# A change to a kernel

A Trainium2 kernel in raw Bass. Each change is traced through the code before it is run; then its result is given, and at the end why.

## The inputs

From the reference program:

~~~python
D_MODEL = 1024
BATCH = 1
SEQ = 256
DEPTH = 1
RNN_WIDTH = 512
RNN_BLOCKS = 8
RNN_BLOCK = RNN_WIDTH // RNN_BLOCKS
RNN_CONV = 4
RG_C = 8.0
NSA_HEADS = 8
NSA_KV_HEADS = 2
HEAD_DIM = 64
NSA_GROUP = NSA_HEADS // NSA_KV_HEADS
NSA_WIDTH = NSA_HEADS * HEAD_DIM
KV_WIDTH = NSA_KV_HEADS * HEAD_DIM
N_NSA_BRANCHES = 3
CMP_LEN = 32
CMP_STRIDE = 16
CMP_HIDDEN = 128
SEL_LEN = 64
SEL_TOPK = 16
WINDOW = 512
Q_BLOCK = 128
SC_WIDTH = 512
SC_CONV = 3
N_MIXERS = 3
N_GROUPS = 4
EXPERTS_PER_GROUP = 8
N_EXPERTS = N_GROUPS * EXPERTS_PER_GROUP
EXPERT_HIDDEN = 256
TOPK_IN_GROUP = 2
IN_SPLITS = (RNN_WIDTH, RNN_WIDTH, NSA_WIDTH) + (KV_WIDTH,) * 6 + (NSA_HEADS * N_NSA_BRANCHES,) + (SC_WIDTH,) * 3 + (N_MIXERS * D_MODEL,)
IN_WIDTH = sum(IN_SPLITS)
RMS_EPS = 1e-6
NEG_INF = -1e30
FORCE_SCORE = 1e6
kernel_name = 'hybrid_rglru_nsa_shortconv_hmoe'
~~~

The reference program's inputs, by name, type and shape:

~~~text
x: float32 [1, 256, 1024]
mix_norm: float32 [1, 1024]
w_in: float32 [1, 1024, 6936]
rnn_conv_w: float32 [1, 4, 512]
rnn_conv_b: float32 [1, 512]
rg_wa: float32 [1, 8, 64, 64]
rg_ba: float32 [1, 8, 64]
rg_wx: float32 [1, 8, 64, 64]
rg_bx: float32 [1, 8, 64]
rg_lambda: float32 [1, 512]
cmp_pe: float32 [1, 2, 32, 64]
cmp_w1: float32 [1, 2, 2048, 128]
cmp_b1: float32 [1, 2, 128]
cmp_w2: float32 [1, 2, 128, 64]
cmp_b2: float32 [1, 2, 64]
q_norm: float32 [1, 64]
k_norm: float32 [1, 3, 64]
sc_conv_w: float32 [1, 3, 512]
w_rnn_out: float32 [1, 512, 1024]
w_nsa_out: float32 [1, 512, 1024]
w_sc_out: float32 [1, 512, 1024]
w_out: float32 [1, 1024, 1024]
ffn_norm: float32 [1, 1024]
router_group_w: float32 [1, 1024, 4]
router_group_b: float32 [1, 4]
router_expert_w: float32 [1, 1024, 32]
router_expert_b: float32 [1, 32]
exp_w_gate: float32 [1, 32, 1024, 256]
exp_w_up: float32 [1, 32, 1024, 256]
exp_w_down: float32 [1, 32, 256, 1024]
~~~

## The kernel

This version passes the check below. Parts that the changes do not touch are left out, as marked.

~~~python
from contextlib import ExitStack
import numpy as np
import concourse.bass as bass
from concourse import mybir
fp32 = mybir.dt.float32
i32 = mybir.dt.int32
ALU = mybir.AluOpType
ACT = mybir.ActivationFunctionType
AX = mybir.AxisListType
P = 128
S, D = 256, 1024
TT = S // P
KD = D // P
W4 = 512
CT = W4 // P
HD = 64
HEADS, GROUPS = 8, 2
HG = HEADS // GROUPS
NCMP, CL, CS = 15, 32, 16
LP = CL // 2
RNN_TAPS, SC_TAPS = 4, 3
NEG = -1e30
EPS = 1e-6
E, EG = 32, 4
NG = E // EG
F = 256
SLOTS = 32
MAXR = S // SLOTS
RING = 6
SLOT = 4096
CB = 512
C_RX, C_RY, C_Q, C_KC, C_KSL, C_KWN, C_SB, C_SC, C_SH, C_MG = (
    0, 512, 1024, 1536, 1792, 2048, 2328, 2840, 3352, 3864)
KVA = C_KWN - C_KC
KVB = C_SB - C_KWN
BR = (0, 2, 1)
LOADS = (["q", "kva", "kvb", "rx", "cmp", "ry", "sb", "sc", "sh"]
         + [f"{x}{b}" for b in BR for x in ("ga", "gb", "w")] + ["wo0", "wo1"])
LI = {n: i for i, n in enumerate(LOADS)}
UNITS = [(0, 0), (1, 0), (0, 1), (1, 1)]
def fills_of_unit(u):
    tt = UNITS[u][1]
    return [f"pt{u}_{br}{sb}" for br in range(2) for sb in range(tt + 1)] + [f"ptc{u}", f"o{u}"]
FILLS = (["par"] + [f"xT{i}" for i in range(4)] + ["q0", "q1", "kvs", "kc", "vc", "kvw0", "kvw1", "rx0", "rx1",
         "qT0", "qT1", "kTs", "kTw", "hid", "ry0", "ry1", "cmp2", "r0", "r1", "i0", "i1", "kcT",
         "sb0", "sb1", "Sc0", "Sc1", "sc0", "sc1"] + fills_of_unit(0) + ["sh0", "sh1"] + fills_of_unit(1)
         + ["ga0_0", "ga0_1"] + fills_of_unit(2) + ["gb0_0", "gb0_1"] + fills_of_unit(3)
         + [f"p0_{i}" for i in range(4)]
         + [f"{x}{b}_{i}" for b in BR[1:] for x, m in (("ga", 2), ("gb", 2), ("p", 4)) for i in range(m)]
         + [f"mT{i}" for i in range(4)] + [f"wo{i}" for i in range(4)]
         + ["x2T0", "x2T1", "rl0", "x2T2", "x2T3", "rl1", "pos"])
FI = {n: i for i, n in enumerate(FILLS)}
LAST_USE = {"q": "q1", "kva": "vc", "kvb": "kvw1", "rx": "rx1", "cmp": "hid", "ry": "ry1", "sb": "sb1", "sc": "sc1",
            "sh": "sh1", "wo0": "wo3", "wo1": "wo3"}
for _b in BR:
    LAST_USE.update({f"ga{_b}": f"ga{_b}_1", f"gb{_b}": f"gb{_b}_1", f"w{_b}": f"p{_b}_3"})
ROWS, _at = {}, 0
for _n, _k in (("cw", 16), ("cb", 4), ("sw", 12), ("ba", 4), ("bx", 4), ("lam", 4), ("b1", 2), ("qn", 1),
               ("kn", 3), ("pe", 32)):
    ROWS[_n] = _at
    _at += _k
NROWS = _at
KR = 36
def trunk(nc, x, mix_norm, w_in, rnn_conv_w, rnn_conv_b, rg_wa, rg_ba, rg_wx, rg_bx, rg_lambda,
# ... lines 65 to 69 left out
    with ctx:
        def sb(name, shape, dt=fp32):
            return ctx.enter_context(nc.sbuf_tensor(name, shape, dt))
        def sem(name):
            return ctx.enter_context(nc.semaphore(name))
        ring = sb("ring", [P, RING, SLOT])
        xT = sb("xT", [P, KD, S])
        tok = sb("tok", [P, TT, D])
        yT = sb("yT", [P, 3, CT, S])
        gate = sb("gate", [P, 4, CB])
        pcol = sb("pcol", [P, NROWS])
        ident = sb("ident", [P, P])
# ... lines 82 to 94 left out
        small = sb("small", [P, P])
# ... lines 96 to 98 left out
        a_att = sb("a_att", [P, 9216 + 320])
        def part(area, at, shape):
            n = int(np.prod(shape))
            v = area[:, at:at + n]
            names = "abcd"[:len(shape)]
            return v.rearrange(f"p ({' '.join(names)}) -> p {' '.join(names)}", **dict(zip(names, shape)))
        CTS = CT * S
# ... lines 106 to 108 left out
        ig = part(a_rnn, 3 * CTS + 16, (CT, S))
        rr = part(a_rnn, 4 * CTS + 16, (CT, S))
        root = part(a_rnn, 0, (CT, S))
        zp = part(a_sc, 0, (CT, S + 4))
        scc = part(a_sc, CTS + 16, (CT, S))
        q_sb = part(a_att, 0, (TT, W4))
        kvs = part(a_att, 1024, (TT, 256))
        kvw = part(a_att, 1536, (TT, 256))
        qT = part(a_att, 2048, (CT, S))
        kT = part(a_att, 3072, (2, GROUPS, S))
        s_sb = part(a_att, 4096, (2, HG, S))
        pT = part(a_att, 6144, (2, TT, HG, P))
        pTc = part(a_att, 8192, (P,))
        pc = part(a_att, 8320, (TT, HEADS, 32))
        cmpT = part(a_att, 8832, (GROUPS, 16))
        kcd = part(a_att, 8864, (GROUPS, P))
        ngs = part(a_att, 9120, (TT, 24))
        coef = part(a_att, 9168, (4, 16))
        l_sb = part(a_att, 9232, (2, HG))
        nm = part(a_att, 9240, (2, HG))
        ssq = part(a_att, 9248, (TT, 12))
        sq12 = part(a_att, 9280, (TT, 12))
        prow = part(a_att, 4096, (P,))
        kcv = part(a_att, 4096, (2, GROUPS, S))
        sqs = part(a_att, 5120, (TT, W4))
        kd = part(a_att, 5120, (2, TT, GROUPS, P))
        cx = part(a_att, 6144, (2, LP, GROUPS * NCMP))
        hid = part(a_att, 7104, (2, GROUPS * NCMP))
        kc_sb = part(a_att, 7168, (GROUPS, HD))
        kc_sq = part(a_att, 7296, (GROUPS, HD))
        vbd = tok[:, 0, 0:GROUPS * HG * HD].rearrange("p (g h d) -> p g h d", g=GROUPS, h=HG)
        gain = part(a_sc, CTS + 16, (D,))
        x1 = part(a_rnn, 0, (TT, D))
# ... lines 142 to 155 left out
        psum = ctx.enter_context(nc.psum_tensor("psum", [P, 8, 512], fp32))
        def bank(n):
            return psum[:, FI[n] % 4, :]
        def bank3(n, a, b):
            return bank(n)[:, 0:a * b].rearrange("p (a b) -> p a b", a=a)
        s_ps = [psum[:, b:b + 2, :].rearrange("p a (h s) -> p h a s", h=2) for b in (4, 6)]
        y_ps = psum[:, 0:4, :]
        xo = psum[:, 4:6, :]
        h_ps = psum[:, 6, :]
        t_ps = psum[:, 7, :]
        slot_full = [sem(f"slot_full{i}") for i in range(RING)]
        bank_full = sem("bank_full")
        bank_free = [sem(f"bank_free{i}") for i in range(4)]
        x_loaded = [sem(f"x_loaded{t}") for t in range(TT)]
        gain_loaded, rows_loaded, small_loaded, x_again = map(sem, (
            "gain_loaded", "rows_loaded", "small_loaded", "x_again"))
        consts, pads = sem("consts"), sem("pads")
        dve_chain, act_chain, pool_chain = sem("dve_chain"), sem("act_chain"), sem("pool_chain")
        x_squares, x_mean, x_root, x_normed = map(sem, ("x_squares", "x_mean", "x_root", "x_normed"))
        qk_mean, qk_root, qk_normed = map(sem, ("qk_mean", "qk_root", "qk_normed"))
        lam_ready, lam_exp, lru_scale = map(sem, ("lam_ready", "lam_exp", "lru_scale"))
        u_ready, r_tanh, th_ready, negth_ready, root_ready = map(sem, (
            "u_ready", "r_tanh", "th_ready", "negth_ready", "root_ready"))
        cx_ready, kc_mean, kc_root, kc_normed = map(sem, ("cx_ready", "kc_mean", "kc_root", "kc_normed"))
        sc_shifted, sc_exped, pc_ready = map(sem, ("sc_shifted", "sc_exped", "pc_ready"))
        scores_full, scores_maxed, scores_exped, probs_ready = map(sem, (
            "scores_full", "scores_maxed", "scores_exped", "probs_ready"))
        y_rnn_ready, y_sc_ready, merged_ready = map(sem, ("y_rnn_ready", "y_sc_ready", "merged_ready"))
        x1_ready, x2_squares, x2_mean, x2_root, x2_normed = map(sem, (
            "x1_ready", "x2_squares", "x2_mean", "x2_root", "x2_normed"))
        g_shifted, g_exped, m_shifted, m_exped, picks_ready, rounds_ready = map(sem, (
            "g_shifted", "g_exped", "m_shifted", "m_exped", "picks_ready", "rounds_ready"))
        kpair_done, down_done, gather_done, hotT_done, hT_done, scatter_done = map(sem, (
            "kpair_done", "down_done", "gather_done", "hotT_done", "hT_done", "scatter_done"))
        hot_ready, hotw_ready, silu_done, h_ready, hT_copied, hotT_copied = map(sem, (
            "hot_ready", "hotw_ready", "silu_done", "h_ready", "hT_copied", "hotT_copied"))
        xg_act, xg_dve, o_act, o_dve, y_ready, stored = map(sem, (
            "xg_act", "xg_dve", "o_act", "o_dve", "y_ready", "stored"))
        def copies(name):
            return 2 if name in ("cmp",) else 1
        def slot_count(name):
            i = LI[name]
            return 16 * sum(copies(LOADS[j]) for j in range(i % RING, i + 1, RING))
        NL = len(LOADS)
        MS = [(NL + j) % RING for j in range(RING)]
        MBASE = [16 * sum(copies(LOADS[j]) for j in range(s, NL, RING)) for s in MS]
        def slot(name):
            return ring[:, LI[name] % RING, :]
        def full(eng, name):
            eng.wait_ge(bank_full, FI[name] + 1)
        def freed(ins, name):
            ins.then_inc(bank_free[FI[name] % 4], 1)
        def bc(ap, shape):
            return ap.to_broadcast(shape)
# ... lines 210 to 215 left out
        def _(sp):
            def columns(name, c0, n):
                dst = slot(name)[:, 0:KD * n].rearrange("p (k n) -> p k n", k=KD)
                sp.dma_start(dst, win_v[:, :, c0:c0 + n]).then_inc(slot_full[LI[name] % RING], 16)
            def whole(name, w):
                dst = slot(name)[:, :].rearrange("p (k n) -> p k n", k=CT)
                sp.dma_start(dst, w[0].rearrange("(k p) n -> p k n", p=P)).then_inc(slot_full[LI[name] % RING], 16)
            def reuse(i):
                if i >= RING:
                    full(sp, LAST_USE[LOADS[i - RING]])
            for i, name in enumerate(LOADS):
                reuse(i)
                if name == "q":
                    columns(name, C_Q, CB)
                elif name == "kva":
                    columns(name, C_KC, KVA)
                elif name == "kvb":
                    columns(name, C_KWN, KVB)
                elif name == "cmp":
                    for kv in range(2):
                        dst = slot(name)[:, kv * LP * P:(kv + 1) * LP * P].rearrange("p (l n) -> p l n", l=LP)
                        sp.dma_start(dst, cmp_w1[0, kv].rearrange("(l p) n -> p l n", p=P)
                                     ).then_inc(slot_full[i % RING], 16)
                elif name in ("rx", "ry", "sb", "sc", "sh"):
# ... lines 240 to 242 left out
                elif name[0:2] == "wo":
                    dst = slot(name)[:, :].rearrange("p (k n) -> p k n", k=KD)
                    sp.dma_start(dst, w_out[0].rearrange("(k p) n -> p k n", p=P)[:, :, int(name[2]) * CB:][:, :, 0:CB]
                                 ).then_inc(slot_full[i % RING], 16)
                else:
                    whole(name, (w_rnn_out, w_nsa_out, w_sc_out)[int(name[1])])
            def experts(g, j):
                s = MS[j]
                if j < 4:
                    dst = ring[:, s, :].rearrange("p (m e n) -> p m e n", m=2, e=EG)
                    for m, w in enumerate((wg_v, wu_v)):
                        src = w[g][:, :, j * 2 * F:(j + 1) * 2 * F] if isinstance(g, int) else \
                            w[bass.ds(g, 1), :, :, j * 2 * F:(j + 1) * 2 * F].rearrange("g p e n -> p (g e) n")
                        sp.dma_start(dst[:, m], src).then_inc(slot_full[s], 16)
                else:
                    dst = ring[:, s, :].rearrange("p (e c n) -> p e c n", e=EG, c=2)
                    for c in range(2):
                        lo = (j - 4) * CB
                        src = wd_v[g][:, :, c, lo:lo + CB] if isinstance(g, int) else \
                            wd_v[bass.ds(g, 1), :, :, c, lo:lo + CB].rearrange("g p e n -> p (g e) n")
                        sp.dma_start(dst[:, :, c, :], src).then_inc(slot_full[s], 16)
            for j in range(6):
                reuse(NL + j)
                experts(0, j)
            def regroup(g, it):
                for j in range(6):
                    if j < 4:
                        sp.wait_ge(kpair_done, it * 4 + (j - 3))
                    else:
                        sp.wait_ge(down_done, it * 2 + (j - 5))
                    experts(g, j)
            with sp.Fori(1, NG) as g:
                regroup(g, g)
            sp.wait_ge(rounds_ready, 1)
            nr = sp.value_load(nrounds[0:1, 0:1], min_val=1, max_val=MAXR)
            with sp.If(nr > 1):
                with sp.Fori(1, nr) as r:
                    with sp.Fori(0, NG) as g:
                        regroup(g, r * NG + g)
            sp.end_ifs()
            for i in range(4):
                sp.wait_ge(y_ready, i + 1)
                t, hf = i // 2, i % 2
                sp.dma_start(out[0, t * P:(t + 1) * P, hf * CB:(hf + 1) * CB], y_sb[:, t, hf * CB:(hf + 1) * CB]
                             ).then_inc(stored, 16)
            sp.wait_ge(stored, 64)
        @block.gpsimd
        def _(pool):
            g = nc.gpsimd
            n = [0]
            def step(ins):
                n[0] += 1
                ins.then_inc(pool_chain, 1)
            def settle():
                pool.wait_ge(pool_chain, n[0])
            step(g.memset(prow[:], 0.0))
            step(g.memset(ident[:], 0.0))
            step(g.memset(tri[:], 1.0))
            step(g.memset(cmask[:], 0.0))
            step(g.memset(nmask[:], 0.0))
            step(g.memset(ngany[:], 1.0))
            settle()
            def rows(name, src, c0=0, c1=P):
                r = ROWS[name]
                g.dma_start(prow[r:r + src.shape[0], c0:c1], src).then_inc(rows_loaded, 16)
            rows("cw", rnn_conv_w[0].rearrange("a (c p) -> (a c) p", p=P))
            rows("cb", rnn_conv_b.rearrange("a (c p) -> (a c) p", p=P))
            rows("sw", sc_conv_w[0].rearrange("a (c p) -> (a c) p", p=P))
            rows("ba", rg_ba[0].rearrange("(c h) i -> c (h i)", h=2))
            rows("bx", rg_bx[0].rearrange("(c h) i -> c (h i)", h=2))
            rows("lam", rg_lambda.rearrange("a (c p) -> (a c) p", p=P))
            rows("b1", cmp_b1[0])
            for c in (0, HD):
                rows("qn", q_norm, c, c + HD)
                rows("kn", k_norm[0], c, c + HD)
            rows("pe", cmp_pe[0].rearrange("v (l j) d -> (v l) (j d)", j=2))
            step(g.affine_select(out=ident[:], in_=ident[:], compare_op=ALU.not_equal, fill=1.0, base=0,
                                 pattern=[[-1, P]], channel_multiplier=1))
            step(g.affine_select(out=cmask[:, P:], in_=cmask[:, P:], compare_op=ALU.is_ge, fill=NEG, base=0,
                                 pattern=[[-1, P]], channel_multiplier=1))
            step(g.affine_select(out=nmask[:], in_=nmask[:], compare_op=ALU.is_ge, fill=NEG, base=1 - CL,
                                 pattern=[[P, TT], [-CS, NCMP]], channel_multiplier=1))
            step(g.affine_select(out=ngany[:], in_=ngany[:], compare_op=ALU.is_ge, fill=0.0, base=1 - CL,
                                 pattern=[[P, TT]], channel_multiplier=1))
            step(g.affine_select(out=tri[:], in_=tri[:], compare_op=ALU.is_gt, fill=0.0, base=0,
                                 pattern=[[1, P]], channel_multiplier=-1))
            step(g.memset(ones[:], 1.0))
            step(g.iota(iot[:], pattern=[[1, SLOTS]], base=0, channel_multiplier=0, allow_small_or_imprecise_dtypes=True))
            step(g.iota(desc[:], pattern=[[-1, E]], base=E, channel_multiplier=0, allow_small_or_imprecise_dtypes=True))
            step(g.iota(thr[:], pattern=[[SLOTS, MAXR]], base=0, channel_multiplier=0, allow_small_or_imprecise_dtypes=True))
            settle()
            g.memset(rxp[:, :, 0:3], 0.0).then_inc(consts, 1)
            step(g.memset(wbd[:], 0.0))
            settle()
            for i, w in enumerate((rg_wa, rg_wx)):
                for hh in range(2):
# ... lines 339 to 345 left out
            g.dma_start(rb[:, 4:KR], router_expert_b[0].partition_broadcast(P)).then_inc(small_loaded, 16)
            g.memset(zp[:, :, 0:2], 0.0).then_inc(pads, 1)
            full(pool, "xT3")
            g.memset(vbd[:], 0.0).then_inc(pads, 1)
            g.memset(pc[:], 0.0).then_inc(pads, 1)
        N_ROWDMA, N_SMALLDMA = 12, 10
        @block.scalar
        def _(act):
            a = nc.scalar
            for t in range(TT):
                act.dma_start(tok[:, t, :], x[0, t * P:(t + 1) * P, :]).then_inc(x_loaded[t], 16)
            act.dma_start(gain[:], mix_norm[0].partition_broadcast(P)).then_inc(gain_loaded, 16)
            for t in range(TT):
                act.wait_ge(x_loaded[t], 16)
                a.activation(xT[:, 4 * t:4 * t + 4, :].rearrange("p k s -> p (k s)"), tok[:, t, :], ACT.Square,
                             accum_out=small[:, t:t + 1]).then_inc(x_squares, 1)
            act.wait_ge(x_mean, 1)
            a.activation(small[:, 4:6], small[:, 2:4], ACT.Sqrt).then_inc(x_root, 1)
            act.wait_ge(lam_ready, 1)
            a.activation(small[:, 24:28], small[:, 20:24], ACT.Exp).then_inc(lam_exp, 1)
            for i in (0, 2):
                full(act, f"xT{i}")
                freed(a.copy(xT[:, 4 * (i % 2):4 * (i % 2) + 4, (i // 2) * P:(i // 2 + 1) * P],
                             bank3(f"xT{i}", 4, P)), f"xT{i}")
            for t in range(TT):
                full(act, f"q{t}")
                freed(a.copy(q_sb[:, t, :], bank(f"q{t}")), f"q{t}")
            full(act, "kvs")
            freed(a.copy(kvs[:], bank3("kvs", 2, 256)), "kvs")
            for i, name in enumerate(("kc", "vc")):
                full(act, name)
                freed(a.copy(kcv[:, i], bank3(name, 2, S)), name)
            for t in range(TT):
                name = f"kvw{t}"
                full(act, name)
                a.activation(ngs[:, t, :], bank(name)[:, 256:280], ACT.Tanh, scale=0.5)
                freed(a.copy(kvw[:, t, :], bank(name)[:, 0:256]), name)
            act.wait_ge(consts, 1)
            for i in range(2):
                full(act, f"rx{i}")
                freed(a.copy(rxp[:, 2 * i:2 * i + 2, 3:3 + S], bank3(f"rx{i}", 2, S)), f"rx{i}")
            act.wait_ge(qk_mean, 1)
            a.activation(sq12[:], ssq[:], ACT.Sqrt).then_inc(qk_root, 1)
            full(act, "hid")
            for kv in range(2):
                ins = a.activation(hid[:, kv, :], bank("hid")[:, kv * 32:kv * 32 + 30], ACT.Gelu_apprx_tanh,
                                   bias=pcol[:, ROWS["b1"] + kv:ROWS["b1"] + kv + 1])
            freed(ins, "hid")
            for i in range(2):
# ... lines 395 to 397 left out
            a.activation(small[0:NCMP, 70:72], small[0:NCMP, 68:70], ACT.Sqrt).then_inc(kc_root, 1)
            act.wait_ge(lru_scale, 1)
            for gname, dst, col in (("r", rg, 40), ("i", ig, 44)):
                for i in range(2):
                    name = f"{gname}{i}"
# ... lines 403 to 418 left out
            def exps(n):
                tt = UNITS[n][1]
                w = P * (tt + 1)
                for br in range(2):
                    act.wait_ge(scores_maxed, 2 * n + br + 1)
                    for hh in range(HG):
                        ins = a.activation(s_sb[:, br, hh, 0:w], s_sb[:, br, hh, 0:w], ACT.Exp,
                                           bias=nm[:, br, hh:hh + 1], accum_out=l_sb[:, br, hh:hh + 1])
                    ins.then_inc(scores_exped, 1)
            def turned(n):
                tt = UNITS[n][1]
                for sbk in range(tt + 1):
                    name = f"pt{n}_0{sbk}"
                    full(act, name)
                    freed(a.copy(pT[:, 0, sbk], bank3(name, HG, P)), name)
                full(act, f"ptc{n}")
                freed(a.copy(pTc[:], bank(f"ptc{n}")[:, 0:P]), f"ptc{n}")
            def output(n):
                g, tt = UNITS[n]
                full(act, f"o{n}")
                freed(a.copy(yT[:, 1, 2 * g:2 * g + 2, tt * P:(tt + 1) * P], bank3(f"o{n}", 2, P)), f"o{n}")
            exps(0)
            act.wait_ge(sc_shifted, 1)
            a.activation(pc[:, :, :, 0:NCMP], pc[:, :, :, 0:NCMP], ACT.Exp).then_inc(sc_exped, 1)
            for i in range(2):
                full(act, f"sc{i}")
                freed(a.copy(scc[:, 2 * i:2 * i + 2, :], bank3(f"sc{i}", 2, S)), f"sc{i}")
            def gates(b, half):
                if b != BR[0]:
                    last = f"p{BR[BR.index(b) - 1]}_{2 * half + 1}"
                    act.wait_ge(bank_free[FI[last] % 4], FI[last] // 4 + 1)
                for t in range(TT):
                    name = f"g{'ab'[half]}{b}_{t}"
                    full(act, name)
                    freed(a.activation(gate[:, 2 * half + t, :], bank(name), ACT.Tanh, scale=0.5), name)
# ... lines 454 to 486 left out
            act.wait_ge(g_shifted, 1)
            a.activation(rt[:, 1, :, 0:4], rt[:, 0, :, 0:4], ACT.Exp).then_inc(g_exped, 1)
            act.wait_ge(m_shifted, 1)
            a.activation(rs[:, 8, :], rs[:, 7, :], ACT.Exp).then_inc(m_exped, 1)
            act.wait_ge(gather_done, 1)
            a.copy(xg[:, 0:4, :], xo[:, 0, :].rearrange("p (k s) -> p k s", k=4)).then_inc(xg_act, 1)
# ... lines 493 to 504 left out
        def _(dve):
            v = nc.vector
            n = [0]
            last = [None]
            def do(ins):
                n[0] += 1
                ins.then_inc(dve_chain, 1)
                last[0] = (dve_chain, n[0])
            def signal(ins, s, value):
                ins.then_inc(s, 1)
                last[0] = (s, value)
            def free(ins, name):
                freed(ins, name)
                last[0] = (bank_free[FI[name] % 4], FI[name] // 4 + 1)
            def settle():
                dve.wait_ge(*last[0])
            def chain(ins):
                do(ins)
                settle()
            def col(name, i=0, rows=slice(0, P)):
                return pcol[rows, ROWS[name] + i:ROWS[name] + i + 1]
            full(dve, "par")
            free(v.tensor_copy(pcol[:], bank("par")[:, 0:NROWS]), "par")
            dve.wait_ge(x_squares, 2)
            signal(v.tensor_scalar(small[:, 2:4], small[:, 0:2], 1.0 / D, EPS, ALU.mult, ALU.add), x_mean, 1)
            settle()
            lam = pcol[:, ROWS["lam"]:ROWS["lam"] + CT]
            chain(v.tensor_scalar(small[:, 16:20], lam, -1.0, None, ALU.mult))
            signal(v.tensor_tensor(small[:, 20:24], small[:, 16:20], lam, ALU.min), lam_ready, 1)
            do(v.tensor_scalar(small[:, 40:44], pcol[:, ROWS["ba"]:ROWS["ba"] + CT], 0.5, None, ALU.mult))
            do(v.tensor_scalar(small[:, 44:48], pcol[:, ROWS["bx"]:ROWS["bx"] + CT], 0.5, None, ALU.mult))
            do(v.tensor_scalar(small[:, 60:61], col("qn"), HD ** -0.5, None, ALU.mult))
            dve.wait_ge(x_root, 1)
            chain(v.reciprocal(small[:, 6:8], small[:, 4:6]))
            dve.wait_ge(gain_loaded, 16)
            for t in range(TT):
                signal(v.scalar_tensor_tensor(tok[:, t, :], tok[:, t, :], small[:, 6 + t:7 + t], gain[:],
                                              ALU.mult, ALU.mult), x_normed, t + 1)
            dve.wait_ge(lam_exp, 1)
            z, w, w2_, acc = (small[:, c:c + CT] for c in (24, 28, 32, 36))
            chain(v.tensor_scalar(w, z, 2.0, None, ALU.add))
            chain(v.reciprocal(w, w))
            chain(v.tensor_tensor(w, w, z, ALU.mult))
            chain(v.tensor_tensor(w2_, w, w, ALU.mult))
            chain(v.tensor_scalar(acc, w2_, 1.0 / 17, None, ALU.mult))
            for k in (15, 13, 11, 9, 7, 5, 3):
                chain(v.scalar_tensor_tensor(acc, acc, 1.0 / k, w2_, ALU.add, ALU.mult))
            chain(v.scalar_tensor_tensor(acc, acc, 1.0, w, ALU.add, ALU.mult))
            chain(v.tensor_scalar(small[:, 16:20], small[:, 16:20], 0.0, -2.0, ALU.max, ALU.mult))
            signal(v.scalar_tensor_tensor(small[:, 48:52], acc, -4.0, small[:, 16:20], ALU.mult, ALU.add), lru_scale, 1)
            for i in (1, 3):
                full(dve, f"xT{i}")
                free(v.tensor_copy(xT[:, 4 * (i % 2):4 * (i % 2) + 4, (i // 2) * P:(i // 2 + 1) * P],
                                   bank3(f"xT{i}", 4, P)), f"xT{i}")
            def wait_freed(eng, name):
                eng.wait_ge(bank_free[FI[name] % 4], FI[name] // 4 + 1)
            wait_freed(dve, "q1")
            heads = q_sb[:].rearrange("p t (h d) -> p (t h) d", d=HD)
            chain(v.tensor_tensor(sqs[:], q_sb[:], q_sb[:], ALU.mult))
            chain(v.tensor_reduce(ssq[:, :, 0:8], sqs[:].rearrange("p t (h d) -> p t h d", d=HD), AX.X, ALU.add))
            wait_freed(dve, "kvw1")
            for i, kk in enumerate((kvs, kvw)):
                chain(v.tensor_tensor(sqs[:, :, 0:P], kk[:, :, 0:P], kk[:, :, 0:P], ALU.mult))
                chain(v.tensor_reduce(ssq[:, :, 8 + 2 * i:10 + 2 * i],
                                      sqs[:, :, 0:P].rearrange("p t (h d) -> p t h d", d=HD), AX.X, ALU.add))
            signal(v.tensor_scalar(ssq[:], ssq[:], 1.0 / HD, EPS, ALU.mult, ALU.add), qk_mean, 1)
            chain(v.tensor_scalar(ngs[:], ngs[:], 0.5, 0.5, ALU.mult, ALU.add))
            for kv in range(2):
                for j in range(2):
                    r = slice(j * HD, (j + 1) * HD)
                    for hi in range(2):
                        src = kcv[r, kv].rearrange("p g (m l j) -> p j l g m", m=CS, j=2)[:, j, :, :, hi:hi + NCMP]
                        lo = hi * 8
                        pe = pcol[r, ROWS["pe"] + kv * LP + lo:ROWS["pe"] + kv * LP + lo + 8]
                        ins = v.tensor_tensor(
                            cx[r, kv, lo:lo + 8, :].rearrange("p l (g n) -> p l g n", g=GROUPS), src,
                            bc(pe.unsqueeze(2).unsqueeze(3), [HD, 8, GROUPS, NCMP]), ALU.add)
                        if kv == 1 and j == 1 and hi == 1:
                            signal(ins, cx_ready, 1)
                        else:
                            do(ins)
            dve.wait_ge(qk_root, 1)
            chain(v.reciprocal(sq12[:], sq12[:]))
            hv = q_sb[:].rearrange("p t (h d) -> p t h d", d=HD)
            do(v.tensor_tensor(hv, hv, bc(sq12[:, :, 0:HEADS].unsqueeze(3), [P, TT, HEADS, HD]), ALU.mult))
            for br, kk in enumerate((kvs, kvw)):
                for j in range(2):
                    c = HEADS + 2 * br
# ... lines 593 to 599 left out
            for t in range(TT):
                full(dve, f"qT{t}")
                free(v.tensor_scalar(qT[:, :, t * P:(t + 1) * P], bank3(f"qT{t}", CT, P), small[:, 60:61], None,
                                     ALU.mult), f"qT{t}")
            for i, name in enumerate(("kTs", "kTw")):
                full(dve, name)
                free(v.tensor_scalar(kT[:, i], bank3(name, GROUPS, S), col("kn", 1 + i), None, ALU.mult), name)
            wait_freed(dve, "rx1")
            for k in range(RNN_TAPS):
                for ct in range(CT):
                    src = rxp[:, ct, k:k + S]
                    wk = col("cw", k * CT + ct)
                    if k == 0:
                        ins = v.tensor_scalar(u[:, ct, :], src, wk, col("cb", ct), ALU.mult, ALU.add)
                    else:
                        ins = v.scalar_tensor_tensor(u[:, ct, :], src, wk, u[:, ct, :], ALU.mult, ALU.add)
                    if k == RNN_TAPS - 1 and ct == CT - 1:
                        signal(ins, u_ready, 1)
                    else:
                        do(ins)
                settle()
            def maxima(n):
                tt = UNITS[n][1]
                w = P * (tt + 1)
                for br in range(2):
                    dve.wait_ge(scores_full, 2 * n + br + 1)
                    if n:
                        full(dve, f"ptc{n - 1}")
                    chain(v.tensor_tensor(s_sb[:, br].rearrange("p (h a) s -> p h a s", a=2)[:, :, :, 0:w],
                                          s_ps[br][:, :, :, 0:w],
                                          bc(cmask[:, 2 * P - w:2 * P].unsqueeze(1).unsqueeze(1), [P, 2, 2, w]), ALU.add))
                    signal(v.tensor_reduce(nm[:, br, :], s_sb[:, br, :, 0:w], AX.X, ALU.max, negate=True),
                           scores_maxed, 2 * n + br + 1)
            def probs(n):
                g, tt = UNITS[n]
                w = P * (tt + 1)
                for br in range(2):
                    dve.wait_ge(scores_exped, 2 * n + br + 1)
                    chain(v.reciprocal(l_sb[:, br, :], l_sb[:, br, :]))
                    gb = ngs[:, tt, :].rearrange("p (h b) -> p h b", b=3)[:, g * HG:(g + 1) * HG, br + 1]
                    chain(v.tensor_tensor(l_sb[:, br, :], l_sb[:, br, :], gb, ALU.mult))
                    signal(v.tensor_tensor(s_sb[:, br, :, 0:w], s_sb[:, br, :, 0:w],
                                           bc(l_sb[:, br, :].unsqueeze(2), [P, HG, w]), ALU.mult),
                           probs_ready, 2 * n + br + 1)
            def turned(n):
                tt = UNITS[n][1]
                for sbk in range(tt + 1):
                    name = f"pt{n}_1{sbk}"
                    full(dve, name)
                    free(v.tensor_copy(pT[:, 1, sbk], bank3(name, HG, P)), name)
            dve.wait_ge(small_loaded, 16 * N_SMALLDMA)
            dve.wait_ge(pads, 3)
            full(dve, "cmp2")
            kv2 = bank("cmp2")[0:NCMP, 0:256].rearrange("p (v g d) -> p v g d", v=2, g=GROUPS)
# ... lines 654 to 797 left out
            def rtv(i, m=E):
                return rt[:, i, :, 0:m]
            def wide(ap, m):
                return bc(ap.unsqueeze(2), [P, TT, m])
            def first(values, top, m, key, dst):
                chain(v.tensor_tensor(rtv(key, m), values, wide(rs[:, top, :], m), ALU.is_equal))
                chain(v.tensor_tensor(rtv(key, m), rtv(key, m), bc(desc[:, 0:m].unsqueeze(1), [P, TT, m]), ALU.mult))
                chain(v.tensor_reduce(rs[:, 11, :], rtv(key, m), AX.X, ALU.max))
                chain(v.tensor_tensor(rtv(dst, m), rtv(key, m), wide(rs[:, 11, :], m), ALU.is_equal))
# ... lines 807 to 815 left out
            def by_group(ap):
                return ap.rearrange("p t (g e) -> p t g e", g=4)
# ... lines 818 to 851 left out
            def one_hot(c, value):
                signal(v.tensor_tensor(hot[:], bc(iot[:].unsqueeze(1).unsqueeze(1), [P, TT, EG, SLOTS]),
                                       bc(posx[:, :, c].unsqueeze(3), [P, TT, EG, SLOTS]), ALU.is_equal),
                       hot_ready, value)
            def one_hot_weighted(c, value):
                settle()
                signal(v.tensor_tensor(hotw[:], hot[:], bc(combx[:, :, c].unsqueeze(3), [P, TT, EG, SLOTS]), ALU.mult),
                       hotw_ready, value)
# ... lines 860 to 886 left out
        def _(pe):
            t_ = nc.tensor
            def open_(name):
                n = FI[name]
                if n >= 4:
                    pe.wait_ge(bank_free[n % 4], n // 4)
            def close(ins, name):
                ins.then_inc(bank_full, 1)
            def wait_freed(name):
                pe.wait_ge(bank_free[FI[name] % 4], FI[name] // 4 + 1)
            def loaded(name):
                pe.wait_ge(slot_full[LI[name] % RING], slot_count(name))
            def view(name, k, n):
                return slot(name)[:, 0:k * n].rearrange("p (k n) -> p k n", k=k)
            def by_tokens(name, w, t, c0, n, dst=None, k_n=KD, lhs=None):
                lhs = xT if lhs is None else lhs
                dst = bank(name)[:, 0:n] if dst is None else dst
                for k in range(k_n):
                    ins = t_.matmul(dst, lhs[:, k, t * P:(t + 1) * P], w[:, k, c0:c0 + n], start=k == 0, stop=k == k_n - 1)
                return ins
            def by_channels(w, cols, dst):
                for k in range(KD):
                    ins = t_.matmul(dst, w[:, k, cols], xT[:, k, :], start=k == 0, stop=k == KD - 1)
                return ins
            def channel_block(load, names):
                loaded(load)
                w = view(load, KD, CB)
                for i, name in enumerate(names):
                    open_(name)
                    for c in range(2):
                        ct = 2 * i + c
                        ins = by_channels(w, slice(ct * P, (ct + 1) * P), bank(name)[:, c * S:(c + 1) * S])
                    close(ins, name)
            pe.wait_ge(consts, 1)
            pe.wait_ge(rows_loaded, 16 * N_ROWDMA)
            open_("par")
            close(t_.transpose(bank("par")[:, 0:P], prow[:, :], ident[:, :]), "par")
            def turn_tokens(names, ready=None):
                for i, name in names:
                    t, k0 = i // 2, 4 * (i % 2)
                    if ready is not None:
                        ready(i)
                    open_(name)
                    for k in range(4):
                        ins = t_.transpose(bank(name)[:, k * P:(k + 1) * P], tok[:, t, (k0 + k) * P:(k0 + k + 1) * P],
                                           ident[:, :])
                    close(ins, name)
            turn_tokens([(i, f"xT{i}") for i in range(4)], lambda i: pe.wait_ge(x_normed, i // 2 + 1))
            for i in range(4):
                wait_freed(f"xT{i}")
            loaded("q")
            for t in range(TT):
                open_(f"q{t}")
                close(by_tokens(f"q{t}", view("q", KD, CB), t, 0, CB), f"q{t}")
            loaded("kva")
            kva = view("kva", KD, KVA)
            open_("kvs")
            for t in range(TT):
                ins = by_tokens("kvs", kva, t, 256, 256, bank("kvs")[:, t * 256:(t + 1) * 256])
            close(ins, "kvs")
            for i, name in enumerate(("kc", "vc")):
                open_(name)
                for g in range(GROUPS):
                    c0 = i * P + g * HD
                    for k in range(KD):
                        for j in range(2):
                            ins = t_.matmul(bank(name)[j * HD:(j + 1) * HD, g * S:(g + 1) * S], kva[:, k, c0:c0 + HD],
                                            xT[:, k, :], start=k == 0, stop=k == KD - 1)
                close(ins, name)
            loaded("kvb")
            for t in range(TT):
                open_(f"kvw{t}")
                close(by_tokens(f"kvw{t}", view("kvb", KD, KVB), t, 0, KVB), f"kvw{t}")
            channel_block("rx", ["rx0", "rx1"])
            pe.wait_ge(qk_normed, 1)
            for t in range(TT):
                open_(f"qT{t}")
                for c in range(CT):
                    ins = t_.transpose(bank(f"qT{t}")[:, c * P:(c + 1) * P], q_sb[:, t, c * P:(c + 1) * P], ident[:, :])
                close(ins, f"qT{t}")
            for br, name in enumerate(("kTs", "kTw")):
                open_(name)
                for g in range(GROUPS):
                    for t in range(TT):
                        ins = t_.transpose(bank(name)[:, g * S + t * P:g * S + (t + 1) * P], kd[:, br, t, g, :],
                                           ident[:, :])
                close(ins, name)
            loaded("cmp")
            pe.wait_ge(cx_ready, 1)
            open_("hid")
            w1 = slot("cmp")[:, :].rearrange("p (v l n) -> p v l n", v=2, l=LP)
            for kv in range(2):
                for lp in range(LP):
                    ins = t_.matmul(bank("hid")[:, kv * 32:kv * 32 + 30], w1[:, kv, lp, :], cx[:, kv, lp, :],
                                    start=lp == 0, stop=lp == LP - 1)
            close(ins, "hid")
            def scores(n):
                g, tt = UNITS[n]
                w = P * (tt + 1)
                for br in range(2):
                    if n:
                        pe.wait_ge(scores_maxed, 2 * n + br - 1)
                    for hh in range(HG):
                        hd = g * HG + hh
                        r = slice((hd % 2) * HD, (hd % 2 + 1) * HD)
                        ins = t_.matmul(s_ps[br][:, hh // 2, hh % 2, 0:w], qT[r, hd // 2, tt * P:(tt + 1) * P], kT[r, br, g, 0:w],
                                        start=True, stop=True)
                    ins.then_inc(scores_full, 1)
# ... lines 995 to 1069 left out
            def gates(b, half):
                name = f"g{'ab'[half]}{b}"
                loaded(name)
                for t in range(TT):
                    open_(f"{name}_{t}")
                    close(by_tokens(f"{name}_{t}", view(name, KD, CB), t, 0, CB), f"{name}_{t}")
            def product(b):
                loaded(f"w{b}")
                for i in range(4):
                    half, t = i // 2, i % 2
                    name = f"p{b}_{i}"
                    open_(name)
                    close(by_tokens(name, view(f"w{b}", CT, D), t, half * CB, CB, k_n=CT, lhs=yT[:, b]), name)
# ... lines 1083 to 1118 left out
            A = rt[:, 9]
# ... lines 1120 to 1124 left out
            def gather(value):
                pe.wait_ge(hot_ready, value)
                hv = hot[:].rearrange("p t e s -> p t (e s)")
                for b in range(2):
                    for k in range(4):
                        for t in range(TT):
                            ins = t_.matmul(xo[:, b, k * P:(k + 1) * P], tok[:, t, (4 * b + k) * P:(4 * b + k + 1) * P],
                                            hv[:, t, :], start=t == 0, stop=t == TT - 1)
                    ins.then_inc(gather_done, 1)
# ... lines 1134 to 1184 left out
NAMES = ['x', 'mix_norm', 'w_in', 'rnn_conv_w', 'rnn_conv_b', 'rg_wa', 'rg_ba', 'rg_wx', 'rg_bx', 'rg_lambda',
# ... lines 1186 to 1189 left out
def kernel(**inputs):
# ... lines 1191 to 1194 left out
    for name in NAMES:
        a = np.ascontiguousarray(inputs[name])
        arrays[f"in_{name}"] = a
        args.append(nc.dram_tensor(f"in_{name}", a.shape, mybir.dt.from_np(a.dtype), kind="ExternalInput").ap())
    args.append(nc.dram_tensor("out_0", (1, S, D), fp32, kind="ExternalOutput").ap())
# ... lines 1200 to 1203 left out
~~~

## The check

Each version is built for the chip and then run in the instruction-level simulator with its race detector on. The run must end, and the outputs must be finite and agree with the reference within bounds. A version can fail by a data race, a semaphore race, a deadlock, NaN or inf, wrong values, a read of memory that it has not written, or a refusal by the build. The simulator fills memory that was never written with NaN and refuses most reads of bytes that still belong to an earlier tile.

## Change 1, to the kernel above

~~~diff
--- before.py
+++ after.py
@@ -41,7 +41,7 @@
 def fills_of_unit(u):
     tt = UNITS[u][1]
     return [f"pt{u}_{br}{sb}" for br in range(2) for sb in range(tt + 1)] + [f"ptc{u}", f"o{u}"]
-FILLS = (["par"] + [f"xT{i}" for i in range(4)] + ["q0", "q1", "kvs", "kc", "vc", "kvw0", "kvw1", "rx0", "rx1",
+FILLS = ([f"xT{i}" for i in range(4)] + ["q0", "q1", "kvs", "kc", "vc", "kvw0", "kvw1", "par", "rx0", "rx1",
          "qT0", "qT1", "kTs", "kTw", "hid", "ry0", "ry1", "cmp2", "r0", "r1", "i0", "i1", "kcT",
          "sb0", "sb1", "Sc0", "Sc1", "sc0", "sc1"] + fills_of_unit(0) + ["sh0", "sh1"] + fills_of_unit(1)
          + ["ga0_0", "ga0_1"] + fills_of_unit(2) + ["gb0_0", "gb0_1"] + fills_of_unit(3)
@@ -128,7 +128,7 @@
         nm = part(a_att, 9240, (2, HG))
         ssq = part(a_att, 9248, (TT, 12))
         sq12 = part(a_att, 9280, (TT, 12))
-        prow = part(a_att, 4096, (P,))
+        prow = part(a_att, 8192, (P,))
         kcv = part(a_att, 4096, (2, GROUPS, S))
         sqs = part(a_att, 5120, (TT, W4))
         kd = part(a_att, 5120, (2, TT, GROUPS, P))
@@ -169,7 +169,7 @@
         x_loaded = [sem(f"x_loaded{t}") for t in range(TT)]
         gain_loaded, rows_loaded, small_loaded, x_again = map(sem, (
             "gain_loaded", "rows_loaded", "small_loaded", "x_again"))
-        consts, pads = sem("consts"), sem("pads")
+        ident_ready, consts, pads = sem("ident_ready"), sem("consts"), sem("pads")
         dve_chain, act_chain, pool_chain = sem("dve_chain"), sem("act_chain"), sem("pool_chain")
         x_squares, x_mean, x_root, x_normed = map(sem, ("x_squares", "x_mean", "x_root", "x_normed"))
         qk_mean, qk_root, qk_normed = map(sem, ("qk_mean", "qk_root", "qk_normed"))
@@ -223,6 +223,8 @@
             def reuse(i):
                 if i >= RING:
                     full(sp, LAST_USE[LOADS[i - RING]])
+            for t in range(TT):
+                sp.dma_start(tok[:, t, :], x[0, t * P:(t + 1) * P, :]).then_inc(x_loaded[t], 16)
             for i, name in enumerate(LOADS):
                 reuse(i)
                 if name == "q":
@@ -295,8 +297,11 @@
                 ins.then_inc(pool_chain, 1)
             def settle():
                 pool.wait_ge(pool_chain, n[0])
+            step(g.memset(ident[:], 0.0))
+            settle()
+            g.affine_select(out=ident[:], in_=ident[:], compare_op=ALU.not_equal, fill=1.0, base=0,
+                            pattern=[[-1, P]], channel_multiplier=1).then_inc(ident_ready, 1)
             step(g.memset(prow[:], 0.0))
-            step(g.memset(ident[:], 0.0))
             step(g.memset(tri[:], 1.0))
             step(g.memset(cmask[:], 0.0))
             step(g.memset(nmask[:], 0.0))
@@ -316,8 +321,6 @@
                 rows("qn", q_norm, c, c + HD)
                 rows("kn", k_norm[0], c, c + HD)
             rows("pe", cmp_pe[0].rearrange("v (l j) d -> (v l) (j d)", j=2))
-            step(g.affine_select(out=ident[:], in_=ident[:], compare_op=ALU.not_equal, fill=1.0, base=0,
-                                 pattern=[[-1, P]], channel_multiplier=1))
             step(g.affine_select(out=cmask[:, P:], in_=cmask[:, P:], compare_op=ALU.is_ge, fill=NEG, base=0,
                                  pattern=[[-1, P]], channel_multiplier=1))
             step(g.affine_select(out=nmask[:], in_=nmask[:], compare_op=ALU.is_ge, fill=NEG, base=1 - CL,
@@ -352,8 +355,6 @@
         @block.scalar
         def _(act):
             a = nc.scalar
-            for t in range(TT):
-                act.dma_start(tok[:, t, :], x[0, t * P:(t + 1) * P, :]).then_inc(x_loaded[t], 16)
             act.dma_start(gain[:], mix_norm[0].partition_broadcast(P)).then_inc(gain_loaded, 16)
             for t in range(TT):
                 act.wait_ge(x_loaded[t], 16)
@@ -361,8 +362,6 @@
                              accum_out=small[:, t:t + 1]).then_inc(x_squares, 1)
             act.wait_ge(x_mean, 1)
             a.activation(small[:, 4:6], small[:, 2:4], ACT.Sqrt).then_inc(x_root, 1)
-            act.wait_ge(lam_ready, 1)
-            a.activation(small[:, 24:28], small[:, 20:24], ACT.Exp).then_inc(lam_exp, 1)
             for i in (0, 2):
                 full(act, f"xT{i}")
                 freed(a.copy(xT[:, 4 * (i % 2):4 * (i % 2) + 4, (i // 2) * P:(i // 2 + 1) * P],
@@ -380,6 +379,8 @@
                 full(act, name)
                 a.activation(ngs[:, t, :], bank(name)[:, 256:280], ACT.Tanh, scale=0.5)
                 freed(a.copy(kvw[:, t, :], bank(name)[:, 0:256]), name)
+            act.wait_ge(lam_ready, 1)
+            a.activation(small[:, 24:28], small[:, 20:24], ACT.Exp).then_inc(lam_exp, 1)
             act.wait_ge(consts, 1)
             for i in range(2):
                 full(act, f"rx{i}")
@@ -523,35 +524,15 @@
                 settle()
             def col(name, i=0, rows=slice(0, P)):
                 return pcol[rows, ROWS[name] + i:ROWS[name] + i + 1]
-            full(dve, "par")
-            free(v.tensor_copy(pcol[:], bank("par")[:, 0:NROWS]), "par")
             dve.wait_ge(x_squares, 2)
             signal(v.tensor_scalar(small[:, 2:4], small[:, 0:2], 1.0 / D, EPS, ALU.mult, ALU.add), x_mean, 1)
             settle()
-            lam = pcol[:, ROWS["lam"]:ROWS["lam"] + CT]
-            chain(v.tensor_scalar(small[:, 16:20], lam, -1.0, None, ALU.mult))
-            signal(v.tensor_tensor(small[:, 20:24], small[:, 16:20], lam, ALU.min), lam_ready, 1)
-            do(v.tensor_scalar(small[:, 40:44], pcol[:, ROWS["ba"]:ROWS["ba"] + CT], 0.5, None, ALU.mult))
-            do(v.tensor_scalar(small[:, 44:48], pcol[:, ROWS["bx"]:ROWS["bx"] + CT], 0.5, None, ALU.mult))
-            do(v.tensor_scalar(small[:, 60:61], col("qn"), HD ** -0.5, None, ALU.mult))
             dve.wait_ge(x_root, 1)
             chain(v.reciprocal(small[:, 6:8], small[:, 4:6]))
             dve.wait_ge(gain_loaded, 16)
             for t in range(TT):
                 signal(v.scalar_tensor_tensor(tok[:, t, :], tok[:, t, :], small[:, 6 + t:7 + t], gain[:],
                                               ALU.mult, ALU.mult), x_normed, t + 1)
-            dve.wait_ge(lam_exp, 1)
-            z, w, w2_, acc = (small[:, c:c + CT] for c in (24, 28, 32, 36))
-            chain(v.tensor_scalar(w, z, 2.0, None, ALU.add))
-            chain(v.reciprocal(w, w))
-            chain(v.tensor_tensor(w, w, z, ALU.mult))
-            chain(v.tensor_tensor(w2_, w, w, ALU.mult))
-            chain(v.tensor_scalar(acc, w2_, 1.0 / 17, None, ALU.mult))
-            for k in (15, 13, 11, 9, 7, 5, 3):
-                chain(v.scalar_tensor_tensor(acc, acc, 1.0 / k, w2_, ALU.add, ALU.mult))
-            chain(v.scalar_tensor_tensor(acc, acc, 1.0, w, ALU.add, ALU.mult))
-            chain(v.tensor_scalar(small[:, 16:20], small[:, 16:20], 0.0, -2.0, ALU.max, ALU.mult))
-            signal(v.scalar_tensor_tensor(small[:, 48:52], acc, -4.0, small[:, 16:20], ALU.mult, ALU.add), lru_scale, 1)
             for i in (1, 3):
                 full(dve, f"xT{i}")
                 free(v.tensor_copy(xT[:, 4 * (i % 2):4 * (i % 2) + 4, (i // 2) * P:(i // 2 + 1) * P],
@@ -569,6 +550,14 @@
                                       sqs[:, :, 0:P].rearrange("p t (h d) -> p t h d", d=HD), AX.X, ALU.add))
             signal(v.tensor_scalar(ssq[:], ssq[:], 1.0 / HD, EPS, ALU.mult, ALU.add), qk_mean, 1)
             chain(v.tensor_scalar(ngs[:], ngs[:], 0.5, 0.5, ALU.mult, ALU.add))
+            full(dve, "par")
+            free(v.tensor_copy(pcol[:], bank("par")[:, 0:NROWS]), "par")
+            lam = pcol[:, ROWS["lam"]:ROWS["lam"] + CT]
+            chain(v.tensor_scalar(small[:, 16:20], lam, -1.0, None, ALU.mult))
+            signal(v.tensor_tensor(small[:, 20:24], small[:, 16:20], lam, ALU.min), lam_ready, 1)
+            do(v.tensor_scalar(small[:, 40:44], pcol[:, ROWS["ba"]:ROWS["ba"] + CT], 0.5, None, ALU.mult))
+            do(v.tensor_scalar(small[:, 44:48], pcol[:, ROWS["bx"]:ROWS["bx"] + CT], 0.5, None, ALU.mult))
+            do(v.tensor_scalar(small[:, 60:61], col("qn"), HD ** -0.5, None, ALU.mult))
             for kv in range(2):
                 for j in range(2):
                     r = slice(j * HD, (j + 1) * HD)
@@ -618,6 +607,18 @@
                     else:
                         do(ins)
                 settle()
+            dve.wait_ge(lam_exp, 1)
+            z, w, w2_, acc = (small[:, c:c + CT] for c in (24, 28, 32, 36))
+            chain(v.tensor_scalar(w, z, 2.0, None, ALU.add))
+            chain(v.reciprocal(w, w))
+            chain(v.tensor_tensor(w, w, z, ALU.mult))
+            chain(v.tensor_tensor(w2_, w, w, ALU.mult))
+            chain(v.tensor_scalar(acc, w2_, 1.0 / 17, None, ALU.mult))
+            for k in (15, 13, 11, 9, 7, 5, 3):
+                chain(v.scalar_tensor_tensor(acc, acc, 1.0 / k, w2_, ALU.add, ALU.mult))
+            chain(v.scalar_tensor_tensor(acc, acc, 1.0, w, ALU.add, ALU.mult))
+            chain(v.tensor_scalar(small[:, 16:20], small[:, 16:20], 0.0, -2.0, ALU.max, ALU.mult))
+            signal(v.scalar_tensor_tensor(small[:, 48:52], acc, -4.0, small[:, 16:20], ALU.mult, ALU.add), lru_scale, 1)
             def maxima(n):
                 tt = UNITS[n][1]
                 w = P * (tt + 1)
@@ -917,10 +918,7 @@
                         ct = 2 * i + c
                         ins = by_channels(w, slice(ct * P, (ct + 1) * P), bank(name)[:, c * S:(c + 1) * S])
                     close(ins, name)
-            pe.wait_ge(consts, 1)
-            pe.wait_ge(rows_loaded, 16 * N_ROWDMA)
-            open_("par")
-            close(t_.transpose(bank("par")[:, 0:P], prow[:, :], ident[:, :]), "par")
+            pe.wait_ge(ident_ready, 1)
             def turn_tokens(names, ready=None):
                 for i, name in names:
                     t, k0 = i // 2, 4 * (i % 2)
@@ -957,6 +955,10 @@
             for t in range(TT):
                 open_(f"kvw{t}")
                 close(by_tokens(f"kvw{t}", view("kvb", KD, KVB), t, 0, KVB), f"kvw{t}")
+            pe.wait_ge(consts, 1)
+            pe.wait_ge(rows_loaded, 16 * N_ROWDMA)
+            open_("par")
+            close(t_.transpose(bank("par")[:, 0:P], prow[:, :], ident[:, :]), "par")
             channel_block("rx", ["rx0", "rx1"])
             pe.wait_ge(qk_normed, 1)
             for t in range(TT):
~~~

### Trace

1. The diff in order.
- `FILLS`: `par` goes from index 0 to 11, after `kvw1`; `xT0`..`kvw1` each drop by one; `rx0` stays 12.
- `prow`: `a_att` offset 4096 becomes 8192.
- New semaphore `ident_ready`.
- SP issues the two `x` loads into `tok` (`x_loaded[t]`); ACT no longer does.
- Pool builds `ident` first and signals `ident_ready`; its later affine_select step is removed.
- ACT: the `lam_ready` wait and the Exp move behind the `kvw` copies.
- DVE: the `pcol` copy and the `lam`/bias scalings move behind the `ngs` scaling; the series for `lru_scale` moves behind the convolution.
- PE: waits `ident_ready` first; `consts`, `rows_loaded` and the `par` transpose move behind `kvw1`.

2. Do the PE fills still match `FILLS`? PE issues xT0..3 (0..3), q0, q1 (4, 5), kvs 6, kc 7, vc 8, kvw0 9, kvw1 10, par 11, rx0 12, rx1 13. `close` counts 1 to 14 in that order. `full(dve, "par")` waits for 12, and the par transpose is the 12th close. `open_("par")` waits `bank_free[3] >= 2`: xT3 freed by DVE gives 1, kc freed by ACT gives 2. `open_("q0")` waits `bank_free[0] >= 1`, from ACT's xT0. The later fill qT1 (15) waits `bank_free[3] >= 3`, from the par free. Each bank's frees are serialised by the fills between them. The counts hold.

3. Does SP's ring reuse still read the right count? `sb` (load 6) waits `full(sp, "q1")`, now 6, and q1 is the 6th close. `full(pool, "xT3")` is now 4, the fourth transpose group, so the `vbd` memset over `tok` still follows the four `xT` transpose groups that read `tok`. Closed by `FI[name] + 1`.

4. Does `prow` at 8192..8319 overlap anything live? `pT` is 6144 plus 2*2*4*128 = 2048, ending at 8192. `pTc` is exactly 8192..8319, and ACT first writes it after fill `ptc0`, long after fill 11. `pc` starts at 8320. The old place would have met `kcv`, now written before par is turned; the new one does not. Writers: Pool memset, `settle()`, then twelve row DMAs (7 + 4 + 1), and PE waits `16 * N_ROWDMA` = 192. No overlap and no unwritten read.

5. `ident`: `step(g.memset(ident[:], 0.0))`, `settle()` waits `pool_chain >= 1`, then the affine_select increments `ident_ready`, on which PE waits 1. No later Pool line among those printed touches `ident`. The next memsets write other tensors. Ordered.

6. The `x` loads: SP has a DMA queue, `tok` has no earlier writer, and ACT waits `x_loaded[t] >= 16` before Square. Each semaphore takes one DMA here. That is sound.

7. Can the moved ACT and DVE waits form a cycle? ACT waits `lam_ready` after freeing kvw1. DVE reaches `lam_ready` after `wait_freed(dve, "kvw1")` and `full(dve, "par")`; PE's par needs kc freed, `consts` and the rows, none of which needs ACT past kvw1. Then ACT does Exp, copies rx0 and rx1, waits `qk_mean`, which DVE signals before par, and gives `qk_root`. DVE waits `qk_root` after the `cx` adds, then the convolution, then `lam_exp`, already given. `lru_scale` is awaited by ACT before the r gates; DVE reaches it with no need of those. Lines 395 to 397 are left out, but `kc_root` there belongs to DVE work behind the series, which does not depend on `lru_scale` being consumed. No cycle shows.

8. Now the DVE data order at the moved head. The old sequence was: `free(v.tensor_copy(pcol[:], ...), "par")`, wait `x_squares`, `signal(... x_mean, 1)`, `settle()`, and then the first read of `pcol` through `lam`. That `settle()` waited for the completion of a Vector instruction later than the copy, and so covered the copy as well.

The new sequence is:
`full(dve, "par")`
`free(v.tensor_copy(pcol[:], bank("par")[:, 0:NROWS]), "par")`
`lam = pcol[:, ROWS["lam"]:ROWS["lam"] + CT]`
`chain(v.tensor_scalar(small[:, 16:20], lam, -1.0, None, ALU.mult))`

Is there a wait between the write and the read? `free` calls `freed`, which increments `bank_free[3]`, and sets `last[0]` to `(bank_free[3], 3 * 0 + 11 // 4 + 1)`, that is value 3. It issues no wait. Only `settle()` waits, and none stands here. `chain` issues its instruction first and waits afterwards. The assignment to `lam` is Python only.

9. Do the bytes overlap? `ROWS["lam"]` is 16 + 4 + 12 + 4 + 4 = 40, so `pcol[:, 40:44]` is read, and the copy writes `pcol[:, 0:82]`. The write is immediately followed by a read of it on the same engine. Does queue order cover that? The Trainium skill's VectorE page says the pipeline drain does not make a same-engine read-after-write safe: without a semaphore the next op may read stale data, the written tail being what was seen stale. So nothing orders the pair.

10. Is there an incidental order? The nearest earlier waits are `full(dve, "par")`, before the copy, and the `dve_chain` wait for `ngs`, also before it. The wait after the tensor_scalar comes too late for its own read. The later readers, the `ba`, `bx` and `qn` scalings and the `cx` adds, stand behind that chain wait on a later Vector instruction, so they are covered as the old ones were. Exactly one access, the `lam` read, is exposed.

11. Do the remaining moved lines add another such pair? In the convolution the last `settle()` waits `u_ready`. The series starts after `wait_ge(lam_exp, 1)`, and every link is a `chain`. It rewrites `small[:, 28:40]` and 16:20, and ACT reads only 20:24. `signal(min)` reads `small[:, 16:20]` after the chain wait. These hold. The removed `settle()` neighbour is different: the `x_mean` one is still there but now guards only `small[:, 2:4]`.

12. Weighing: the slot, bank, semaphore and overlap changes are sound. The `lam` read of `pcol` directly after its copy has no wait on any schedule, since the old cover was the `settle()` between them. The race detector should report that pair before any wrong value in `lru_scale` reaches an output. Forecast: a data race on `pcol` between two Vector instructions.

Verdict before the run: it fails with a data race (chance of passing: 4 in 100).

### Result

The version failed with a data race.

~~~text
RaceCondition: Single-core race (core 0)
READ(pcol) without proper synchronization with prior op WRITE(pcol) which is DVE instruction #15, but this READ is only synchronized with DVE instructions through #14.
Prior Instruction I-573 : DVE TensorCopy wait:S[bank_full]>=12 out=[dt.float32@pcol_set:[[82, 128], [1, 82]]] in=[dt.float32@psum_set+1536:[[4096, 128], [1, 82]]]  update:S[bank_free3]++1
Current Instruction I-574 : DVE TensorScalarPtr out=[dt.float32@small_set+16:[[128, 128], [1, 4]]] in=[dt.float32@pcol_set+40:[[82, 128], [1, 4]], -1] op0=AluOpType.mult reverse0=False op1=AluOpType.bypass reverse1=False apply_transpose=False is_tensor_scalar_addr=False is_scalar_tensor_tensor=False is_tensor_tensor_scan=False negate_second_output=False  update:S[dve_chain]++1
~~~

## Trying a fix

Steps 8 to 10 found it: the reported write I-573 is the `pcol` copy, the unsynchronised read I-574 the `lam` slice at column 40. A repair must wait on `bank_free3` between them; `settle()` directly after `free` does so for every later reader.

~~~diff
--- before.py
+++ after.py
@@ -553,4 +553,5 @@
             full(dve, "par")
             free(v.tensor_copy(pcol[:], bank("par")[:, 0:NROWS]), "par")
+            settle()
             lam = pcol[:, ROWS["lam"]:ROWS["lam"] + CT]
             chain(v.tensor_scalar(small[:, 16:20], lam, -1.0, None, ALU.mult))
~~~

`settle()` waits for `bank_free[3]` at 3, reached only after the frees of `xT3`, `kc` and `par`. The first two precede the copy, so the wait adds no cycle. The next increment there is the free of `qT1`, issued later by Vector itself, so no semaphore race arises. The remaining risk is a fault in a left-out line that this race hid; the printed orders of the moved series look sound. Chance of passing: 90 in 100.

The patched version passed the check.

The run confirms the cause: one wait on the copy's own increment clears the reported pair, and no second fault showed; the patched version was not run on a chip. It is a real cure and gives up no part of the change. "A repair must wait on `bank_free3`" is too strong: a wait for a later Vector instruction, placed before the read, also covers the copy.

## Why change 1 failed

The deciding rule: a Vector read of bytes that the previous Vector instruction wrote needs a wait that covers that writer, or an explicit drain; the Trainium skill's VectorE page says that the automatic pipeline drain does not make such a read safe. Before the change, the `settle()` behind `x_mean` was that cover.

A chip is exposed too: the page reports stale reads measured on trn2. Whether these four columns would come back stale was not run.

The trace in hindsight. Steps 8 to 10 decided it; steps 8 and 10 hold.

Step 11 is false in "ACT reads only 20:24". ACT also reads `small[:, 2:4]` and `small[0:NCMP, 68:70]`. Its list of rewritten columns, "`small[:, 28:40]` and 16:20", omits 48:52, the `lru_scale` result. Its "every link is a `chain`" is false as well: the last instruction of the series is a `signal` on `lru_scale`, with no wait behind it. None of these slips exposes another access in the printed lines.

Step 9 names only the written tail as what was seen stale. The page also reports a `[P,1]` statistic, read by the next op as its scalar operand, stale in every element. The conclusion of the step stands.

Step 7 placed the `kc_root` work by a guess about left-out lines. The patched version, which differs from the failing one by one `settle()`, settles that doubt for the simulator: its run ends, and its counts and the `prow` placement are accepted.

To carry over. When a block is moved within one engine's stream, find, for each write whose bytes the same engine reads later, the wait that stood between that write and the first such read, and check that a wait which covers the write still stands there. A helper that increments and records a semaphore, as `free` does, is not a wait.
